# A change to a kernel

A Trainium2 kernel in Tile. Each change is traced through the code before it is run; then its result is given, and at the end why.

## The inputs

From the reference program:

~~~python
D_MODEL = 1024
BATCH = 1
SEQ = 1024
DEPTH = 1
CTX_LEN = 256
GRID_W = 64
MIX_WIDTH = D_MODEL
LRU_WIDTH = MIX_WIDTH // 2
LRU_BLOCK = 64
LRU_HEADS = LRU_WIDTH // LRU_BLOCK
LRU_C = 8.0
SSD_INNER = MIX_WIDTH - LRU_WIDTH
SSD_HEAD_DIM = 64
SSD_HEADS = SSD_INNER // SSD_HEAD_DIM
SSD_GROUPS = 2
SSD_HPG = SSD_HEADS // SSD_GROUPS
SSD_STATE = 128
SSD_CHUNK = 128
SSD_XBC = SSD_INNER + 2 * SSD_GROUPS * SSD_STATE
SSD_DT = 2 * SSD_HEADS
CONV_K = 4
CONV_LEFT = 1
D_FF = 4 * D_MODEL
N_SCAN_COLS = LRU_WIDTH + SSD_XBC + SSD_DT
N_IN_COLS = N_SCAN_COLS + LRU_WIDTH + SSD_INNER
N_MOD = 6
EPS = 1e-6
kernel_name = 'hybrid_rglru_ssd_prefix_dit_block'
~~~

The reference program's inputs, by name, type and shape:

~~~text
x: float32 [1, 1024, 1024]
c: float32 [1, 1024]
ctx: float32 [1, 256, 1024]
c_ctx: float32 [1024]
ada_w: float32 [1, 1024, 6144]
ada_b: float32 [1, 6144]
norm1_g: float32 [1, 1024]
norm2_g: float32 [1, 1024]
w_in: float32 [1, 1024, 2576]
lru_conv_w: float32 [1, 4, 512]
lru_conv_b: float32 [1, 512]
lru_wa: float32 [1, 2, 8, 64, 64]
lru_ba: float32 [1, 2, 512]
lru_wx: float32 [1, 2, 8, 64, 64]
lru_bx: float32 [1, 2, 512]
lru_lambda: float32 [1, 2, 512]
ssd_conv_w: float32 [1, 4, 1024]
ssd_conv_b: float32 [1, 1024]
ssd_dt_bias: float32 [1, 2, 8]
ssd_a_log: float32 [1, 2, 8]
ssd_d: float32 [1, 8]
ssd_norm_g: float32 [1, 512]
w_out: float32 [1, 1024, 1024]
mlp_w1: float32 [1, 1024, 4096]
mlp_w2: float32 [1, 4096, 1024]
final_g: float32 [1024]
~~~

## The kernel

This version passes the check below. Parts that the changes do not touch are left out, as marked.

~~~python
from contextlib import ExitStack
import concourse.bass as bass
import concourse.tile as tile
from concourse import mybir
from concourse._compat import with_exitstack
F32 = mybir.dt.float32
F32R = mybir.dt.float32r
AF = mybir.ActivationFunctionType
ALU = mybir.AluOpType
PSUM = bass.MemoryType.PSUM
DRAM = bass.MemoryType.DRAM
P = 128
D = 1024
NK = 8
NT = 8
NCH = 10
L = 1024
LC = 256
LT = L + LC
# ... lines 20 to 27 left out
def kernel_body(
    ctx: ExitStack,
# ... lines 30 to 36 left out
    ada_w: bass.AP,
    ada_b2: bass.AP,
# ... lines 39 to 45 left out
):
    nc = tc.nc
    vec, act, pool, pe = nc.vector, nc.scalar, nc.gpsimd, nc.tensor
    cst = ctx.enter_context(tc.tile_pool(name="cst", bufs=1))
    dram = ctx.enter_context(tc.tile_pool(name="dram", bufs=1, space=DRAM))
    psm = ctx.enter_context(tc.tile_pool(name="psm", bufs=4, space=PSUM))
    psa = ctx.enter_context(tc.tile_pool(name="psa", bufs=2, space=PSUM))
    pst = ctx.enter_context(tc.tile_pool(name="pst", bufs=2, space=PSUM))
    def mm_ps(name):
        return psm.tile([P, 512], F32, tag="mm", name=name)
    def a_ps(name):
        return psa.tile([P, 512], F32, tag="a", name=name)
    def t_ps(name):
# ... lines 59 to 66 stand in the diff
    x1_dram = dram.tile([NT, P, D], F32, name="x1_dram")
    fmv = cst.tile([P, V_N], F32, name="fmv")
    nc.sync.dma_start(fmv, fmv_in)
    c5 = cst.tile([P, 4, P], F32, name="c5")
    nc.sync.dma_start(c5, cst_in[:, 0:4, :])
    rowv = cst.tile([P, R_N], F32, name="rowv")
    ident, tri_le, tri_ge = c5[:, 0, :], c5[:, 1, :], c5[:, 2, :]
    eps = cst.tile([P, 1], F32, name="eps")
    vec.memset(eps, EPS)
    ones = cst.tile([P, P], F32, name="ones")
    vec.memset(ones, 1.0)
# ... lines 78 to 80 left out
    def tab(out_, in_, func, **kw):
        ins = act.activation(out_, in_, func, **kw).ins
        if last_tab[0] is not None:
            tc.add_manual_dep(
                ins,
                last_tab[0].name,
                mybir.DependencyInfo(mybir.DependencyClass.NoSync, mybir.DependencyReason.DATA),
                reason="activation table order",
            )
        last_tab[0] = ins
    def split(hi, lo, src):
        act.copy(hi, src)
        vec.tensor_sub(lo, src, hi.bitcast(F32))
    def softplus(out_, v, n, tmp):
        w, s, q = (tmp[:, j * n : (j + 1) * n] for j in range(3))
        act.activation(w, v, AF.Abs)
        tab(w, w, AF.Exp, scale=-1.0)
        vec.tensor_scalar(s, w, 2.0, None, ALU.add)
        vec.reciprocal(s, s)
        vec.tensor_tensor(s, s, w, ALU.mult)
        vec.tensor_tensor(w, s, s, ALU.mult)
        vec.tensor_scalar(q, w, 1.0 / 19.0, None, ALU.mult)
        for m in (17, 15, 13, 11, 9, 7, 5, 3):
            vec.scalar_tensor_tensor(q, q, 1.0 / m, w, ALU.add, ALU.mult)
        vec.scalar_tensor_tensor(q, q, 1.0, s, ALU.add, ALU.mult)
        vec.tensor_scalar(w, v, 0.0, None, ALU.max)
# ... lines 107 to 119 stand in the diff
            return wp.tile([P, 1056], F32, tag="raw", name=name, bufs=2)
        def load_split(src, n, name, scale=None, quads=2):
            res = []
            for q in range(quads):
                raw = raw_tile(f"{name}r{q}")[:, : 4 * n]
                nc.sync.dma_start(raw, src[:, 4 * q * n : 4 * (q + 1) * n])
                if scale is not None:
                    rv = raw.rearrange("p (k m) -> p k m", k=4)
                    vec.tensor_tensor(rv, rv, scale.unsqueeze(1).to_broadcast([P, 4, n]), ALU.mult)
                for r in range(2):
                    hi = wp.tile([P, 528], F32R, tag="whi", name=f"{name}h{q}{r}")[:, : 2 * n]
                    lo = wp.tile([P, 528], F32R, tag="wlo", name=f"{name}l{q}{r}")[:, : 2 * n]
                    split(hi, lo, raw[:, 2 * r * n : 2 * (r + 1) * n])
                    for t in range(2):
                        res.append((hi[:, t * n : (t + 1) * n], lo[:, t * n : (t + 1) * n]))
            return res
        sil = cst.tile([P, 16], F32, name="sil")
        tab(sil, fmv[:, V_C : V_C + 16], AF.Silu)
        silr = cst.tile([P, 8, 4], F32R, name="silr")
        sv = sil.rearrange("p (k v) -> p k v", v=2)
        vec.tensor_copy(silr[:, :, 0:2], sv)
        vec.tensor_sub(silr[:, :, 2:4], sv, silr[:, :, 0:2].bitcast(F32))
        def half_split(raw, name):
            res = []
            for r in range(2):
                hi = wp.tile([P, 528], F32R, tag="whi", name=f"{name}h{r}")[:, :512]
                lo = wp.tile([P, 528], F32R, tag="wlo", name=f"{name}l{r}")[:, :512]
                split(hi, lo, raw[:, r * 512 : (r + 1) * 512])
                res.append((hi, lo))
            return res
        xt = [None] * NCH
        def load_x(i):
            t = blk(f"xt{i}")
            src = x[i * P : (i + 1) * P, :] if i < NT else cx[(i - NT) * P : (i - NT + 1) * P, :]
            nc.sync.dma_start(t[:, :D], src)
# ... lines 155 to 158 left out
        def norm_x(g):
            lo_i, hi_i = groups[g]
            for i in range(lo_i, hi_i):
                junk = blk(f"sq{i}")
                act.activation(junk[:, :D], xt[i][:, :D], AF.Square, accum_out=ss[:, i : i + 1])
            tab(rs[:, lo_i:hi_i], ss[:, lo_i:hi_i], AF.Sqrt, bias=eps, scale=1.0 / D)
            vec.reciprocal(rs[:, lo_i:hi_i], rs[:, lo_i:hi_i])
            for i in range(lo_i, hi_i):
                vec.tensor_scalar(xt[i][:, :D], xt[i][:, :D], rs[:, i : i + 1], None, ALU.mult)
# ... lines 168 to 171 left out
        for k in range(NK):
            for hf in range(2):
                raw = blk(f"ada1r{k}{hf}")
                nc.sync.dma_start(raw[:, :1024], ada_w[k * P : (k + 1) * P, hf * 1024 : (hf + 1) * 1024])
                for n, parts in enumerate(half_split(raw, f"ada1{k}{hf}")):
                    for j, w in enumerate(parts):
                        pe.matmul(
                            pr[2 * hf + n][:4, :],
# ... lines 180 to 182 left out
                            stop=(k == NK - 1 and j == 1),
                        )
            if k == 1:
                norm_x(0)
                xnt.extend(blk(f"xnt{j}") for j in range(4))
                for kk in range(NK):
                    pt = t_ps(f"px{kk}")
                    for i in range(4):
                        pe.transpose(pt[:, i * P : (i + 1) * P], xt[i][:, kk * P : (kk + 1) * P], ident)
                    vec.tensor_copy(xnt[kk // 2][:, (kk % 2) * 512 : (kk % 2) * 512 + 512], pt)
# ... lines 193 to 195 left out
        tri = wp.tile([P, 512], F32, tag="mtmp", name="tri", bufs=2)
# ... lines 197 to 199 left out
        ptm = t_ps("ptm")
        for n in range(4):
            rows = wp.tile([P, 512], F32, tag="mtmp", name=f"rows{n}", bufs=2)
            (vec.tensor_copy if n % 2 else act.copy)(rows[:4, :], pr[n][:4, :])
# ... lines 204 to 212 left out
        vec.tensor_tensor(
# ... lines 214 to 216 left out
            ALU.add,
        )
        gsc = cst.tile([P, 8, 2], F32, name="gsc")
        vec.scalar_tensor_tensor(
            gsc,
            mod1[:, 8:16, :],
            1.0,
            fmv[:, V_N1 : V_N1 + 8].unsqueeze(2).to_broadcast([P, 8, 2]),
            ALU.add,
# ... lines 226 to 232 stand in the diff
            return tuple(t[:, o * P : (o + 1) * P] for t in ag[g][k])
        def modulate(hi, lo, src, n, scale, bias, tmp, k):
            act.activation(hi, src, AF.Identity, bias=bias, scale=scale)
            vec.tensor_scalar(tmp[:, :n], src, scale, bias, ALU.mult, ALU.add)
            (pool if k % 2 else vec).tensor_tensor(lo, tmp[:, :n], hi.bitcast(F32), ALU.subtract)
        def norm1_group(g):
# ... lines 239 to 241 left out
            for k in range(NK):
                if g == 0:
                    pt = xnt[k // 2][:, (k % 2) * 512 : (k % 2) * 512 + 512]
                else:
                    pt = t_ps(f"pt{g}{k}")
                    for i in range(lo_i, hi_i):
                        pe.transpose(
                            pt[:, (i - lo_i) * P : (i - lo_i + 1) * P], xt[i][:, k * P : (k + 1) * P], ident
                        )
                tmp = wp.tile([P, 512], F32, tag="mtmp", name=f"mt{g}{k}", bufs=2)
                modulate(
                    ag[g][k][0],
                    ag[g][k][1],
                    pt[:, :n],
# ... lines 256 to 261 left out
        def in_proj(wt, evac, name, ctx_too):
            for pi, (a, b) in enumerate(PIECES[: 3 if ctx_too else 2]):
                ps = mm_ps(f"{name}p{pi}")
                n = b - a
                for k in range(NK):
                    wh, wl = wt[k]
                    hh, hl = ag[pi][k]
                    pe.matmul(ps[:, :n], wh, hh, start=(k == 0), stop=False)
                    pe.matmul(ps[:, :n], wh, hl, start=False, stop=False)
                    pe.matmul(ps[:, :n], wl, hh, start=False, stop=(k == NK - 1))
                evac(pi, a, n, ps)
        def pad_tile(name):
            t = blk(name)
# ... lines 275 to 279 left out
        def conv(u, src, w, b):
            act.activation(u[:, :NU], src[:, 0:NU], AF.Identity, bias=b, scale=w[:, 0:1])
            for k in range(1, 4):
                vec.scalar_tensor_tensor(
                    u[:, :NU], src[:, k : k + NU], w[:, k : k + 1], u[:, :NU], ALU.mult, ALU.add
# ... lines 285 to 288 left out
        def lru_params():
            vec.tensor_scalar(nlam, fmv[:, V_LAM : V_LAM + 8], -1.0, None, ALU.mult)
            softplus(negcl, nlam, 8, blk("spl"))
            vec.tensor_scalar(halfcl, negcl, 4.0, None, ALU.mult)
            vec.tensor_scalar(negcl, negcl, -8.0, None, ALU.mult)
        def lru_in(f, wt):
            lxp = pad_tile(f"lxp{f}")
            dst = lxp[:, 1:1025].rearrange("p (r c) -> p c r", c=64)
            def evac(pi, a, n, ps):
                if pi < 2:
                    act.copy(dst[:, 32 * pi : 32 * pi + 32, :], ps.rearrange("p (c r) -> p c r", r=16))
                else:
                    act.copy(lxp[:, 1027:1283], ps[:, :n])
            in_proj(wt, evac, f"lx{f}", True)
            return lxp
        def lru(f, lxp):
            u = blk(f"u{f}")
            conv(u, lxp, fmv[:, V_LCW + 4 * f : V_LCW + 4 * f + 4], fmv[:, V_LCB + f : V_LCB + f + 1])
            uh, ul = blk(f"uh{f}", F32R), blk(f"ul{f}", F32R)
            nu = 1282
# ... lines 309 to 316 stand in the diff
            for d in range(2):
                col = 2 * f + d
                for g, dst in ((0, rr), (1, ii)):
                    gt = blk(f"g{f}{d}{g}")
                    wsl = slice((2 * d + g) * P, (2 * d + g + 1) * P)
                    bias = fmv[:, (V_BA, V_BX)[g] + col : (V_BA, V_BX)[g] + col + 1]
                    for a, b, o in upieces:
                        n = b - a
                        ps = a_ps(f"gp{f}{d}{g}{o}")
                        pe.matmul(ps[:, :n], gh[:, wsl], uh[:, a:b], start=True, stop=False)
                        pe.matmul(ps[:, :n], gh[:, wsl], ul[:, a:b], start=False, stop=False)
                        pe.matmul(ps[:, :n], gl[:, wsl], uh[:, a:b], start=False, stop=True)
                        tab(gt[:, o : o + n], ps[:, :n], AF.Sigmoid, bias=bias)
                    dst.append(gt)
            for d in range(2):
                col = 2 * f + d
                aa = blk(f"a{f}{d}")
                tab(aa[:, :LT], rr[d][:, :LT], AF.Exp, scale=negcl[:, col : col + 1])
                tab(rr[d][:, :LT], rr[d][:, :LT], AF.Tanh, scale=halfcl[:, col : col + 1])
                aas.append(aa)
            for d in range(2):
                tab(rr[d][:, :LT], rr[d][:, :LT], AF.Sqrt)
            for d in range(2):
                r, iu, aa = rr[d], ii[d], aas[d]
                vec.tensor_tensor(iu[:, :L], iu[:, :L], u[:, :L], ALU.mult)
                vec.tensor_tensor(iu[:, L:LT], iu[:, L:LT], u[:, 1026:1282], ALU.mult)
                vec.scalar_tensor_tensor(r[:, :LT], aa[:, :LT], 1.0, r[:, :LT], ALU.add, ALU.mult)
                vec.tensor_tensor(r[:, :LT], r[:, :LT], iu[:, :LT], ALU.mult)
                h = iu
                if d == 0:
                    vec.tensor_tensor_scan(h[:, L:LT], aa[:, L:LT], r[:, L:LT], 0.0, op0=ALU.mult, op1=ALU.add)
                    vec.tensor_tensor_scan(
                        h[:, :L], aa[:, :L], r[:, :L], h[:, LT - 1 : LT], op0=ALU.mult, op1=ALU.add
                    )
                else:
                    vec.tensor_tensor_scan(
                        h[:, LT - 1 :: -1],
                        aa[:, LT - 1 :: -1],
                        r[:, LT - 1 :: -1],
                        0.0,
                        op0=ALU.mult,
                        op1=ALU.add,
                    )
                hs.append(h)
            vec.tensor_tensor(hs[0][:, :L], hs[0][:, :L], hs[1][:, :L], ALU.add)
            nc.sync.dma_start(y_dram[f], hs[0][:, :L])
        dtr = cst.tile([P, NCH, 16], F32, name="dtr")
        def zd_half(hf, wt):
            for i in range(NT):
                ps = mm_ps(f"zd{hf}{i}")
                for k in range(NK):
                    wh, wl = wt[k]
                    hh, hl = tok(k, i)
# ... lines 370 to 376 stand in the diff
                    nc.sync.dma_start(z_dram[i, :, 0:248], zt[:, 16:264])
                else:
                    nc.sync.dma_start(z_dram[i, :, 248:512], zt)
            if hf == 0:
                for i in (8, 9):
                    ps = mm_ps(f"zdc{i}")
                    for k in range(NK):
# ... lines 384 to 387 left out
                        pe.matmul(ps[:, :16], hl, wh[:, :16], start=False, stop=(k == NK - 1))
                    vec.tensor_copy(dtr[:, i, :], ps[:, :16])
        def ssd_in(j, wt, ctx_too):
# ... lines 391 to 393 left out
            def evac(pi, a, n, ps):
                o = 1 + a if pi < 2 else 1027
                act.copy(xp[:, o : o + n], ps[:, :n])
            in_proj(wt, evac, f"xb{j}", ctx_too)
            return xp
        def ssd_conv(j, xp):
            v = blk(f"v{j}")
            conv(v, xp, fmv[:, V_SCW + 4 * j : V_SCW + 4 * j + 4], fmv[:, V_SCB + j : V_SCB + j + 1])
            tab(v[:, :1282], v[:, :1282], AF.Silu)
            return v
        def ccol(c):
            return c * P if c < NT else 1026 + (c - NT) * P
        b_fm, b_tm, c_fm = [None, None], [None, None], [None, None]
        x_tm = []
        def ssd_b(g, v):
            b_fm[g] = v
            bt = blk(f"btm{g}")
            for c0, c1 in ((0, 4), (4, 8), (8, 10)):
                pt = t_ps(f"bt{g}{c0}")
                for c in range(c0, c1):
                    pe.transpose(pt[:, (c - c0) * P : (c - c0 + 1) * P], v[:, ccol(c) : ccol(c) + P], ident)
                act.copy(bt[:, c0 * P : c1 * P], pt[:, : (c1 - c0) * P])
            b_tm[g] = bt
        def ssd_x(f, v):
            if f == 0:
                x_tm.extend(blk(f"xtm{j}") for j in range(5))
            for c0, c1 in ((0, 4), (4, 8), (8, 10)):
                pt = t_ps(f"xt{f}{c0}")
                for c in range(c0, c1):
                    pe.transpose(pt[:, (c - c0) * P : (c - c0 + 1) * P], v[:, ccol(c) : ccol(c) + P], ident)
                for c in range(c0, c1, 2):
                    dst = x_tm[c // 2][:, :1024].rearrange("p (j m) -> p j m", j=2)[:, :, f * P : (f + 1) * P]
                    src = pt[:, (c - c0) * P : (c - c0 + 2) * P].rearrange("p (j m) -> p j m", j=2)
                    act.copy(dst, src)
        def xtm(c):
            return x_tm[c // 2][:, (c % 2) * 512 : (c % 2) * 512 + 512]
        cbt = [None, None]
        cbd = cst.tile([P, NT, 2], F32, name="cbd")
        def ssd_cb(g):
            cb = blk(f"cb{g}")
            for c0 in (0, 4):
                ps = t_ps(f"cb{g}{c0}")
                for c in range(c0, c0 + 4):
                    pe.matmul(
                        ps[:, (c - c0) * P : (c - c0 + 1) * P],
# ... lines 439 to 461 left out
        kap = cst.tile([P, NT, 8], F32, name="kap")
# ... lines 463 to 489 left out
        def bc64(ap8):
            return ap8.unsqueeze(2).to_broadcast([P, 8, 64])
        def h64(ap512):
            return ap512.rearrange("p (h m) -> p h m", h=8)
        def ssd_state(d, c, prev, dst):
            xw = sp.tile([P, 512], F32, tag="xw", name=f"xw{d}{c}", bufs=1)
            vec.tensor_tensor(h64(xw), h64(xtm(c)), bc64(dec[:, d, c, :]), ALU.mult)
            ps = a_ps(f"st{d}{c}")
            for g in range(2):
                pe.matmul(
                    ps[:, g * 256 : (g + 1) * 256],
                    b_tm[g][:, c * P : (c + 1) * P],
                    xw[:, g * 256 : (g + 1) * 256],
                    start=True,
                    stop=True,
                )
            if prev is None:
                vec.tensor_copy(dst, ps)
            else:
                vec.tensor_tensor(h64(dst), h64(prev), bc64(etot[:, d, c, :]), ALU.mult)
                vec.tensor_tensor(dst, dst, ps, ALU.add)
        def m_group(c, g):
            sg = a_ps(f"sg{c}{g}")
            for d in range(2):
                hs = slice(8 * d + 4 * g, 8 * d + 4 * g + 4)
                for part, src in ((0, a_hi), (1, a_lo)):
                    zt = sp.tile([P, 512], F32R, tag="zz", name=f"z{c}{g}{d}{part}", bufs=2)
                    dst = zt.rearrange("p (h l) -> p h l", h=4)
                    pool.affine_select(
                        dst,
                        src[:, c, hs].bitcast(F32).unsqueeze(2).to_broadcast([P, 4, P]),
# ... lines 521 to 526 left out
                    pe.matmul(
                        sg,
                        (gt_r, lt_r)[d],
                        zt,
# ... lines 531 to 533 left out
            dd = sp.tile([P, 4, P], F32, tag="dd", name=f"dd{c}{g}", bufs=1)
# ... lines 535 to 543 left out
            gm = sp.tile([P, 4, P], F32, tag="gm", name=f"gm{c}{g}", bufs=2)
            tab(gm.rearrange("p h l -> p (h l)"), sg, AF.Exp)
            for h in range(4):
                vec.scalar_tensor_tensor(
                    gm[:, h, :],
                    dd[:, h, :],
                    dtv[:, c, 8 + 4 * g + h : 8 + 4 * g + h + 1],
                    gm[:, h, :],
                    ALU.add,
                    ALU.mult,
                )
            cb = cbt[g][:, c * P : (c + 1) * P].unsqueeze(1).to_broadcast([P, 4, P])
# ... lines 556 to 562 stand in the diff
                for h in range(4):
                    hh = 4 * g + h
                    pe.matmul(
                        yd[:, hh * 64 : (hh + 1) * 64],
                        gm[:, h, :],
                        xtm(c)[:, hh * 64 : (hh + 1) * 64],
# ... lines 569 to 576 stand in the diff
                    pe.matmul(
                        yo[:, g * 256 : (g + 1) * 256],
                        c_fm[g][:, c * P : (c + 1) * P],
                        prev[:, g * 256 : (g + 1) * 256],
# ... lines 581 to 604 stand in the diff
                    pv = t_ps(f"pv{n}{hf}")
                    pe.matmul(pv, ones, acc[:, hf * 512 : (hf + 1) * 512], start=True, stop=True)
                    act.copy(gb[0:1, hf * 512 : (hf + 1) * 512], pv[0:1, :])
                nc.sync.dma_start((g1_dram if n == 0 else g2_dram), gb[0:1, :D])
            else:
                pv = t_ps(f"pv{n}")
                for j in range(8):
                    pe.matmul(pv[:, j : j + 1], acc[:, j * P : (j + 1) * P], ones[:, 0:1], start=True, stop=True)
                vec.tensor_copy(mod2[:, n - 1, :], pv[:, :8])
                if n == 2:
# ... lines 615 to 624 stand in the diff
        wts = {}
        def fetch(step):
            if step >= len(wl_order):
                return
            kind, j = wl_order[step]
            if kind == "zd":
                wts[step] = load_split(w_zd[j], 264, f"wz{j}")
            else:
                wts[step] = load_split(w_fm[fm_index[(kind, j)]], 128, f"w{kind}{j}")
        fetch(0)
        norm1_group(0)
        norm_x(1)
        norm_x(2)
        fetch(1)
# ... lines 639 to 649 stand in the diff
            elif kind == "zd":
                zd_half(j, wts[step])
                nxt = ssd_dt if j == 0 else None
            elif kind == "B":
                xp = ssd_in(4 + j, wts[step], True)
                nxt = lambda j=j, xp=xp: ssd_b(j, ssd_conv(4 + j, xp))
            elif kind == "C":
                xp = ssd_in(6 + j, wts[step], False)
                def nxt(j=j, xp=xp):
                    c_fm[j] = ssd_conv(6 + j, xp)
                    ssd_cb(j)
            elif kind == "X":
# ... lines 662 to 690 stand in the diff
                dtv[:, :NT, 8 + 4 * g : 12 + 4 * g],
                cbd[:, :, g].unsqueeze(2).to_broadcast([P, NT, 4]),
                ALU.mult,
            )
# ... lines 695 to 766 stand in the diff
                        rs2[:, c, g : g + 1],
                        rowv[:, R_NG + g * 256 : R_NG + (g + 1) * 256],
                        ALU.mult,
                        ALU.mult,
# ... lines 771 to 781 stand in the diff
                if half == 0:
                    hi, lo = (t[:, i * P : (i + 1) * P] for t in cat_l[k])
                else:
                    hi = cat_s[i][:, k * P : (k + 1) * P]
                    lo = cat_s[i][:, 512 + k * P : 512 + (k + 1) * P]
                wh, wl = wt[k]
                pe.matmul(ps, hi, wh, start=(k == 0), stop=False)
                pe.matmul(ps, hi, wl, start=False, stop=False)
                pe.matmul(ps, lo, wh, start=False, stop=(k == 3))
        for q in range(4):
# ... lines 792 to 804 stand in the diff
        nc.sync.dma_start(g_bc, g1_dram[0].partition_broadcast(P))
        x1 = []
        for i in range(NT):
            t = xp_.tile([P, D], F32, name=f"x1_{i}")
            nc.sync.dma_start(t, x1_dram[i])
            x1.append(t)
        ss1 = cst.tile([P, NT], F32, name="ss1")
        rs1 = cst.tile([P, NT], F32, name="rs1")
        for q in range(4):
            cs = slice(q * 256, (q + 1) * 256)
            nxt_w = None
            if q < 3:
                cn = slice((q + 1) * 256, (q + 2) * 256)
                nxt_w = load_split(w_out[q + 1, :, 1024:], 256, f"ws{q + 1}", scale=g_bc[:, cn], quads=1)
            for i in range(NT):
                ps = mm_ps(f"ws{q}{i}")
                wo_mm(ps[:, :256], q, i, wq, 1)
                vec.tensor_tensor(x1[i][:, cs], x1[i][:, cs], ps[:, :256], ALU.add)
                if q == 3:
                    junk = xp_.tile([P, 1024], F32, tag="junk", name=f"x1j{i}", bufs=1)
                    act.activation(junk, x1[i], AF.Square, accum_out=ss1[:, i : i + 1])
                    tab(rs1[:, i : i + 1], ss1[:, i : i + 1], AF.Sqrt, bias=eps, scale=1.0 / D)
                    vec.reciprocal(rs1[:, i : i + 1], rs1[:, i : i + 1])
            wq = nxt_w
        cctx.close()
        wctx.close()
        mp = mctx.enter_context(tc.tile_pool(name="mp", bufs=1, side="right", reuse_waits="tile"))
        h2 = []
        for k in range(NK):
            h2.append((mp.tile([P, L], F32R, name=f"h2h{k}"), mp.tile([P, L], F32R, name=f"h2l{k}")))
        for hf in range(2):
            xn = []
            for i in range(4 * hf, 4 * hf + 4):
                t = mp.tile([P, D], F32, tag="hid", name=f"xn{i}", bufs=6)
                vec.tensor_scalar(t, x1[i], rs1[:, i : i + 1], None, ALU.mult)
                xn.append(t)
            for k in range(NK):
                pt = t_ps(f"h2t{hf}{k}")
                for i in range(4):
                    pe.transpose(pt[:, i * P : (i + 1) * P], xn[i][:, k * P : (k + 1) * P], ident)
                tmp = mp.tile([P, 512], F32, tag="mtmp", name=f"m2t{hf}{k}", bufs=2)
                c0 = hf * 512
                modulate(
                    h2[k][0][:, c0 : c0 + 512],
                    h2[k][1][:, c0 : c0 + 512],
                    pt,
                    512,
                    gsc2[:, k : k + 1],
                    mod2[:, 0, k : k + 1],
# ... lines 854 to 857 left out
        acc = x1
        fg_bc = xp_.tile([P, D], F32, tag="junk", name="fg_bc", bufs=1)
        nc.sync.dma_start(g_bc, g2_dram[0].partition_broadcast(P))
        nc.sync.dma_start(fg_bc, fg_in.partition_broadcast(P))
        def mlp_w(ft):
            r1 = mp.tile([P, 1024], F32, tag="raw", name=f"w1r{ft}", bufs=2)
# ... lines 864 to 867 left out
            r2 = mp.tile([P, 1024], F32, tag="raw", name=f"w2r{ft}", bufs=2)
# ... lines 869 to 871 left out
            for s in range(2):
                w2h.append(mp.tile([P, 512], F32R, tag="w2h", name=f"w2h{ft}{s}", bufs=6))
                w2l.append(mp.tile([P, 512], F32R, tag="w2l", name=f"w2l{ft}{s}", bufs=6))
                split(w2h[s][:, :512], w2l[s][:, :512], r2[:, s * 512 : (s + 1) * 512])
            return w1h, w1l, w2h, w2l
        def mlp1(ft, w1h, w1l):
            hh = mp.tile([P, L], F32R, tag="hid", name=f"hh{ft}", bufs=6)
            hl = mp.tile([P, L], F32R, tag="hid", name=f"hl{ft}", bufs=6)
            for hf in range(2):
                cs = slice(hf * 512, (hf + 1) * 512)
# ... lines 882 to 887 left out
                r = mp.tile([P, 512], F32, tag="mtmp", name=f"r{ft}{hf}", bufs=2)
# ... lines 889 to 909 left out
        def finish(i):
            xr = mp.tile([P, D], F32, tag="xr", name=f"xr{i}", bufs=2)
# ... lines 912 to 914 left out
            vec.scalar_tensor_tensor(xr, acc[i], rsf[:, i : i + 1], fg_bc, ALU.mult, ALU.mult)
            nc.sync.dma_start(out[i * P : (i + 1) * P, :], xr[:, :D])
        prev = None
        for c in range(NF // 2):
            wv, hid = [], []
            for t in range(2):
                w = mlp_w(2 * c + t)
                wv.append(w)
                hid.append(mlp1(2 * c + t, w[0], w[1]))
            if prev is not None:
# ... lines 925 to 927 left out
def _layout(i):
    import numpy as np
    f = np.float32
    asc = np.ascontiguousarray
    def fm(v):
        return np.asarray(v).reshape(-1, P).T
    g = {k: np.asarray(v) for k, v in i.items()}
    a = {}
    a["x"] = asc(g["x"][0].reshape(16, 64, D).transpose(1, 0, 2).reshape(L, D))
    a["cx"] = asc(g["ctx"][0])
    cc = np.stack([g["c"][0], g["c_ctx"]], 1).reshape(8, P, 2).transpose(1, 0, 2).reshape(P, 16)
    per_f = lambda v, nf: v.reshape(-1, nf, P).transpose(2, 1, 0).reshape(P, -1)
    a["fmv"] = asc(
        np.concatenate(
            [
                cc,
                fm(g["ada_b"][0]),
# ... lines 945 to 957 left out
    a["row"] = asc(
        np.concatenate(
            [g["ssd_dt_bias"].reshape(-1), g["ssd_a_log"].reshape(-1), g["ssd_d"][0], g["ssd_norm_g"][0]]
        )
    )
    a["fg"] = asc(g["final_g"])
    r = np.arange(P)
    a["cst"] = asc(
# ... lines 966 to 969 left out
                r[:, None] >= r[None, :],
                r[:, None] % 2 == r[None, :],
                r[:, None] > r[None, :],
                r[:, None] < r[None, :],
            ],
            1,
        ).astype(f)
    )
    a["ada_w"] = asc(g["ada_w"][0])
# ... lines 979 to 985 stand in the diff
    gw = np.zeros((4, P, 2, 2, P), f)
    for gi, nm in enumerate(("lru_wa", "lru_wx")):
        for d in range(2):
            for h in range(8):
                s = (h % 2) * 64
                gw[h // 2, s : s + 64, d, gi, s : s + 64] = g[nm][0, d, h]
    a["gate_w"] = asc(gw.reshape(4, P, 512))
    a["w_out"] = asc(np.stack([kt(g["w_out"][0][:, q * 256 : (q + 1) * 256]) for q in range(4)]))
    a["w1"] = asc(np.stack([kt(g["mlp_w1"][0][:, q * P : (q + 1) * P]) for q in range(32)]))
    a["w2"] = asc(g["mlp_w2"][0].reshape(32, P, D))
    return a
def kernel(**inputs):
# ... lines 998 to 1004 left out
    for name, a in _layout(inputs).items():
        arrays[f"in_{name}_dram"] = a
        args.append(
            nc.dram_tensor(f"in_{name}_dram", a.shape, _mybir.dt.from_np(a.dtype), kind="ExternalInput").ap()
        )
    args.append(nc.dram_tensor("out_0_dram", (L, D), F32, kind="ExternalOutput").ap())
# ... lines 1011 to 1014 left out
    return _np.ascontiguousarray(y.reshape(64, 16, D).transpose(1, 0, 2)).reshape(1, L, D)
~~~

## The check

Each version is built for the chip and then run in the instruction-level simulator with its race detector on. The run must end, and the outputs must be finite and agree with the reference within bounds. A version can fail by a data race, a semaphore race, a deadlock, NaN or inf, wrong values, a read of memory that it has not written, or a refusal by the build. The simulator fills memory that was never written with NaN and refuses most reads of bytes that still belong to an earlier tile. Tile gives a tile its slot at its first write; tiles of one tag take their slots in the order in which the code first writes them, while other ready work may be reordered; a deadlock over slots is found when the kernel is built.

## Change 1, to the kernel above

~~~diff
--- before.py
+++ after.py
@@ -59,8 +59,6 @@
         return pst.tile([P, 512], F32, tag="t", name=name)
     z_dram = dram.tile([NT, P, 512], F32, name="z_dram")
     y_dram = dram.tile([4, P, L], F32, name="y_dram")
-    pb_dram = dram.tile([NT, P, 512], F32, name="pb_dram")
-    ys_dram = dram.tile([NT, P, 512], F32, name="ys_dram")
     lg_dram = dram.tile([4, P, L], F32, name="lg_dram")
     g1_dram = dram.tile([1, D], F32, name="g1_dram")
     g2_dram = dram.tile([1, D], F32, name="g2_dram")
@@ -107,13 +105,10 @@
         vec.scalar_tensor_tensor(out_, q, 2.0, w, ALU.mult, ALU.add)
     with ExitStack() as mctx:
         wctx, hctx, cctx, sctx = ExitStack(), ExitStack(), ExitStack(), ExitStack()
-        xctx, lctx = ExitStack(), ExitStack()
-        wp = wctx.enter_context(tc.tile_pool(name="wp", bufs=6, side="right", reuse_waits="tile"))
+        wp = wctx.enter_context(tc.tile_pool(name="wp", bufs=5, side="right", reuse_waits="tile"))
         hp = hctx.enter_context(tc.tile_pool(name="hp", bufs=14, reuse_waits="tile"))
         actx = ExitStack()
         ap_ = actx.enter_context(tc.tile_pool(name="ap", bufs=1, side="right", reuse_waits="tile"))
-        apc = xctx.enter_context(tc.tile_pool(name="apc", bufs=1, side="right", reuse_waits="tile"))
-        lp = lctx.enter_context(tc.tile_pool(name="lp", bufs=1, side="right", reuse_waits="tile"))
         def blk(name, dt=F32):
             return hp.tile([P, BLK], dt, tag="b", name=name)
         def raw_tile(name):
@@ -226,7 +221,7 @@
             ALU.mult,
         )
         ag = []
-        for pl, g, n in ((ap_, 0, 512), (ap_, 1, 512), (apc, 2, LC)):
+        for pl, g, n in ((ap_, 0, 512), (ap_, 1, 512), (ap_, 2, LC)):
             ag.append([tuple(pl.tile([P, n], F32R, name=f"a{w}{g}{k}") for w in "hl") for k in range(NK)])
         def tok(k, i):
             g, o = (i // 4, i % 4) if i < NT else (2, i - NT)
@@ -309,8 +304,8 @@
             split(uh[:, :nu], ul[:, :nu], u[:, :nu])
             graw = raw_tile(f"graw{f}")[:, :512]
             nc.sync.dma_start(graw, gate_w[f])
-            gh = lp.tile([P, 512], F32R, tag="gh", name=f"gh{f}", bufs=1)
-            gl = lp.tile([P, 512], F32R, tag="gl", name=f"gl{f}", bufs=1)
+            gh = wp.tile([P, 512], F32R, tag="gh", name=f"gh{f}", bufs=1)
+            gl = wp.tile([P, 512], F32R, tag="gl", name=f"gl{f}", bufs=1)
             split(gh, gl, graw)
             upieces = ((0, 512, 0), (512, 1024, 512), (1026, 1282, 1024))
             rr, ii, aas, hs = [], [], [], []
@@ -370,7 +365,7 @@
                     pe.matmul(ps[:, :264], hh, wh, start=(k == 0), stop=False)
                     pe.matmul(ps[:, :264], hh, wl, start=False, stop=False)
                     pe.matmul(ps[:, :264], hl, wh, start=False, stop=(k == NK - 1))
-                zt = wp.tile([P, 264], F32, tag="zt", name=f"zt{hf}{i}", bufs=2)
+                zt = wp.tile([P, 512], F32, tag="zt", name=f"zt{hf}{i}", bufs=3)[:, :264]
                 act.copy(zt, ps[:, :264])
                 if hf == 0:
                     vec.tensor_copy(dtr[:, i, :], zt[:, :16])
@@ -556,7 +551,7 @@
             vec.tensor_tensor(gm, gm, cb, ALU.mult)
             return gm
         ss2 = cst.tile([P, NT, 2], F32, name="ss2")
-        def y_chunk(c, prev_f, prev_b, sz, yv, t):
+        def y_chunk(c, prev_f, prev_b, sz, yv):
             yd = t_ps(f"yd{c}")
             for g in range(2):
                 gm = m_group(c, g)
@@ -569,8 +564,10 @@
                         start=True,
                         stop=True,
                     )
-            vec.tensor_tensor(h64(t), h64(xtm(c)), bc64(kap[:, c, :]), ALU.mult)
-            vec.tensor_tensor(yv, yd, t, ALU.add)
+            tt = blk(f"yt{c}")
+            t2 = tt[:, 0:512]
+            vec.tensor_tensor(h64(t2), h64(xtm(c)), bc64(kap[:, c, :]), ALU.mult)
+            vec.tensor_tensor(yv, yd, t2, ALU.add)
             for d, prev in ((0, prev_f), (1, prev_b)):
                 yo = a_ps(f"yo{c}{d}")
                 for g in range(2):
@@ -581,24 +578,31 @@
                         start=True,
                         stop=True,
                     )
+                t = tt[:, (1 - d) * 512 : (1 - d) * 512 + 512]
                 vec.tensor_tensor(h64(t), h64(yo), bc64(eacs[:, d, c, :]), ALU.mult)
                 vec.tensor_tensor(yv, yv, t, ALU.add)
             vec.tensor_tensor(yv, yv, sz, ALU.mult)
             for g in range(2):
-                junk = t[:, g * 256 : (g + 1) * 256]
+                junk = tt[:, g * 256 : (g + 1) * 256]
                 act.activation(
                     junk, yv[:, g * 256 : (g + 1) * 256], AF.Square, accum_out=ss2[:, c, g : g + 1]
                 )
         mod2 = cst.tile([P, 2, 8], F32, name="mod2")
         gsc2 = cst.tile([P, 8], F32, name="gsc2")
-        def ada2(n):
-            acc = blk(f"aacc{n}")[:, :D]
-            vec.memset(acc, 0.0)
-            nc.sync.dma_start(acc[0:1, :], ada_b2[n : n + 1, :])
-            for k in range(NK):
-                raw = raw_tile(f"ada2r{n}{k}")[:, :D]
-                nc.sync.dma_start(raw, ada_w[k * P : (k + 1) * P, (2 + n) * D : (3 + n) * D])
+        aaccs = {}
+        def ada2(unit):
+            n, k = unit // NK, unit % NK
+            if k == 0:
+                aaccs[n] = blk(f"aacc{n}")[:, :D]
+                vec.memset(aaccs[n], 0.0)
+                nc.sync.dma_start(aaccs[n][0:1, :], ada_b2[n : n + 1, :])
+            acc = aaccs[n]
+            raw = raw_tile(f"ada2r{n}{k}")[:, :D]
+            nc.sync.dma_start(raw, ada_w[k * P : (k + 1) * P, (2 + n) * D : (3 + n) * D])
+            with tc.high_priority():
                 vec.scalar_tensor_tensor(acc, raw, sil[:, 2 * k : 2 * k + 1], acc, ALU.mult, ALU.add)
+            if k < NK - 1:
+                return
             if n in (0, 3):
                 gb = blk(f"gb{n}")
                 for hf in range(2):
@@ -615,10 +619,21 @@
                     vec.scalar_tensor_tensor(
                         gsc2, mod2[:, 1, :], 1.0, fmv[:, V_N2 : V_N2 + 8], ALU.add, ALU.mult
                     )
+        def lru_gate(f):
+            ge, yl = blk(f"ge{f}"), blk(f"yl{f}")
+            nc.sync.dma_start(ge[:, :L], lg_dram[f])
+            nc.sync.dma_start(yl[:, :L], y_dram[f])
+            tab(ge[:, :L], ge[:, :L], AF.Gelu_apprx_tanh)
+            vec.tensor_tensor(
+                ge[:, :L].rearrange("p (c r) -> p c r", r=16),
+                yl[:, :L].rearrange("p (r c) -> p c r", c=64),
+                ge[:, :L].rearrange("p (c r) -> p c r", r=16),
+                ALU.mult,
+            )
+            nc.sync.dma_start(y_dram[f], ge[:, :L])
         wl_order = [("lx", f) for f in range(4)]
-        wl_order += [("zd", 0), ("zd", 1)]
+        wl_order += [("zd", 0), ("zd", 1)] + [("lg", f) for f in range(4)]
         wl_order += [("B", 0), ("C", 0), ("B", 1), ("C", 1)] + [("X", f) for f in range(4)]
-        wl_order += [("lg", f) for f in range(4)]
         fm_index = {}
         for n_, (kind, j) in enumerate([w for w in wl_order if w[0] != "zd"]):
             fm_index[(kind, j)] = n_
@@ -639,11 +654,11 @@
         norm1_group(1)
         norm1_group(2)
         lru_params()
-        lxps, ges = {}, {}
+        lxps = {}
         xps = {}
-        pend = [None]
-        def run_step(step):
-            kind, j = wl_order[step]
+        pend = None
+        ada_units = {st: range(4 * i, 4 * i + 4) for i, st in enumerate(range(10, 18))}
+        for step, (kind, j) in enumerate(wl_order):
             if kind == "lx":
                 lxps[j] = lru_in(j, wts[step])
                 nxt = lambda j=j: lru(j, lxps[j])
@@ -662,29 +677,32 @@
                 xp = ssd_in(j, wts[step], True)
                 nxt = lambda j=j, xp=xp: ssd_x(j, ssd_conv(j, xp))
             else:
-                ge = blk(f"ge{j}")
-                def evac(pi, a, n, ps, ge=ge):
-                    act.copy(ge[:, a : a + n], ps[:, :n])
+                def evac(pi, a, n, ps):
+                    t = wp.tile([P, 512], F32, tag="zt", name=f"lgt{j}{pi}", bufs=3)
+                    act.copy(t, ps)
+                    nc.sync.dma_start(lg_dram[j, :, a : a + n], t)
                 in_proj(wts[step], evac, f"lg{j}", False)
-                ges[j] = ge
-                def nxt(j=j):
-                    if j % 2:
-                        for jj in (j - 1, j):
-                            tab(ges[jj][:, :L], ges[jj][:, :L], AF.Gelu_apprx_tanh)
-                            nc.sync.dma_start(lg_dram[jj], ges[jj][:, :L])
+                nxt = None
             fetch(step + 2)
-            if pend[0] is not None:
-                pend[0]()
-            pend[0] = nxt
-        for step in range(14):
-            run_step(step)
-            if step in (5, 7, 9, 11):
-                ada2((step - 5) // 2)
-        pend[0]()
-        pend[0] = None
-        lctx.close()
-        xctx.close()
+            if pend is not None:
+                pend()
+            pend = nxt
+            for unit in ada_units.get(step, ()):
+                ada2(unit)
+            if 10 <= step < 14:
+                lru_gate(step - 10)
+        pend()
+        actx.close()
+        catp = cctx.enter_context(tc.tile_pool(name="catp", bufs=8, side="right", reuse_waits="tile"))
         sp = sctx.enter_context(tc.tile_pool(name="sp", bufs=1, side="right", reuse_waits="tile"))
+        cat_l = []
+        for f in range(4):
+            gg = blk(f"gg{f}")
+            nc.sync.dma_start(gg[:, :L], y_dram[f])
+            hi = catp.tile([P, L], F32R, tag="cl", name=f"clh{f}")
+            lo = catp.tile([P, L], F32R, tag="cl", name=f"cll{f}")
+            split(hi, lo, gg[:, :L])
+            cat_l.append((hi, lo))
         for g in range(2):
             vec.tensor_tensor(
                 kap[:, :, 4 * g : 4 * g + 4],
@@ -695,72 +713,47 @@
         vec.tensor_tensor(
             kap, kap, rowv[:, R_D : R_D + 8].unsqueeze(1).to_broadcast([P, NT, 8]), ALU.add
         )
-        def pb_load(c):
-            t = sp.tile([P, 512], F32, tag="pb", name=f"pb{c}", bufs=2)
-            nc.sync.dma_start(t, pb_dram[c])
-            return t
-        def st_tile(name):
-            return wp.tile([P, 512], F32, tag="mtmp", name=name, bufs=2)
-        cur = st_tile("sb9")
-        ssd_state(1, 9, None, cur)
-        for c in (8, 7, 6, 5, 4, 3, 2, 1):
-            nxt_s = st_tile(f"sb{c}")
-            ssd_state(1, c, cur, nxt_s)
-            cur = nxt_s
-            nc.sync.dma_start(pb_dram[7 if c == 8 else c - 1], cur)
-        cur = st_tile("sfc8")
-        ssd_state(0, 8, None, cur)
-        nxt_s = st_tile("sfc9")
-        ssd_state(0, 9, cur, nxt_s)
-        cur = nxt_s
-        for c in range(NT):
-            if c % 2 == 0:
-                zb = blk(f"zb{c}")
-                nc.sync.dma_start(
-                    zb[:, :1024].rearrange("p (j m) -> p j m", j=2),
-                    z_dram[c : c + 2].rearrange("j p m -> p j m"),
-                )
-                tab(zb[:, :1024], zb[:, :1024], AF.Silu)
-            o = (c % 2) * 512
-            yb = blk(f"yb{c}")
-            y_chunk(c, cur, pb_load(c), zb[:, o : o + 512], yb[:, 0:512], yb[:, 512:1024])
-            nc.sync.dma_start(ys_dram[c], yb[:, 0:512])
-            if c < NT - 1:
-                nxt_s = st_tile(f"sf{c}")
-                ssd_state(0, c, cur, nxt_s)
-                cur = nxt_s
-        for step in range(14, 18):
-            run_step(step)
-        pend[0]()
-        sctx.close()
-        actx.close()
-        catp = cctx.enter_context(tc.tile_pool(name="catp", bufs=8, side="right", reuse_waits="tile"))
-        cat_l = []
-        for f in range(4):
-            yg, gg = blk(f"yg{f}"), blk(f"gg{f}")
-            nc.sync.dma_start(yg[:, :L], y_dram[f])
-            nc.sync.dma_start(gg[:, :L], lg_dram[f])
-            vec.tensor_tensor(
-                gg[:, :L].rearrange("p (c r) -> p c r", r=16),
-                yg[:, :L].rearrange("p (r c) -> p c r", c=64),
-                gg[:, :L].rearrange("p (c r) -> p c r", r=16),
-                ALU.mult,
-            )
-            hi = catp.tile([P, L], F32R, tag="cl", name=f"clh{f}")
-            lo = catp.tile([P, L], F32R, tag="cl", name=f"cll{f}")
-            split(hi, lo, gg[:, :L])
-            cat_l.append((hi, lo))
+        pbs = [catp.tile([P, 1024], F32, tag="cs", name=f"pb{j}") for j in range(4)]
+        prev_b = [pbs[c // 2][:, (c % 2) * 512 : (c % 2) * 512 + 512] for c in range(NT)]
+        sb0 = wp.tile([P, 512], F32, tag="mtmp", name="sb0", bufs=2)
+        ssd_state(1, 9, None, sb0)
+        ssd_state(1, 8, sb0, prev_b[7])
+        for c in range(7, 0, -1):
+            ssd_state(1, c, prev_b[c], prev_b[c - 1])
+        sf0 = wp.tile([P, 512], F32, tag="mtmp", name="sfc0", bufs=2)
+        ssd_state(0, 8, None, sf0)
+        cur = wp.tile([P, 512], F32, tag="mtmp", name="sfc1", bufs=2)
+        ssd_state(0, 9, sf0, cur)
         cat_s = []
         rs2 = cst.tile([P, NT, 2], F32, name="rs2")
         for hf in range(2):
+            zbs, ybs = [], []
+            for q in (2 * hf, 2 * hf + 1):
+                zb = blk(f"zb{q}")
+                nc.sync.dma_start(
+                    zb[:, :1024].rearrange("p (j m) -> p j m", j=2),
+                    z_dram[2 * q : 2 * q + 2].rearrange("j p m -> p j m"),
+                )
+                tab(zb[:, :1024], zb[:, :1024], AF.Silu)
+                zbs.append(zb)
+            for j, q in enumerate((2 * hf, 2 * hf + 1)):
+                yb = catp.tile([P, 1024], F32, tag="cs", name=f"yb{q}")
+                ybs.append(yb)
+                for c in (2 * q, 2 * q + 1):
+                    o = (c % 2) * 512
+                    y_chunk(c, cur, prev_b[c], zbs[j][:, o : o + 512], yb[:, o : o + 512])
+                    if c < NT - 1:
+                        nxt_s = wp.tile([P, 512], F32, tag="mtmp", name=f"sf{c}", bufs=2)
+                        ssd_state(0, c, cur, nxt_s)
+                        cur = nxt_s
             sl = slice(4 * hf, 4 * hf + 4)
             tab(rs2[:, sl], ss2[:, sl], AF.Sqrt, bias=eps, scale=1.0 / 256)
             vec.reciprocal(rs2[:, sl], rs2[:, sl])
             for c in range(4 * hf, 4 * hf + 4):
-                yb = catp.tile([P, 512], F32, tag="yb", name=f"yr{c}", bufs=2)
-                nc.sync.dma_start(yb, ys_dram[c])
+                o = (c % 2) * 512
+                yb = ybs[(c - 4 * hf) // 2]
                 for g in range(2):
-                    ysl = yb[:, g * 256 : (g + 1) * 256]
+                    ysl = yb[:, o + g * 256 : o + (g + 1) * 256]
                     vec.scalar_tensor_tensor(
                         ysl,
                         ysl,
@@ -771,11 +764,11 @@
                     )
                 pt = t_ps(f"yt{c}")
                 for k in range(4):
-                    pe.transpose(pt[:, k * P : (k + 1) * P], yb[:, k * P : (k + 1) * P], ident)
+                    pe.transpose(pt[:, k * P : (k + 1) * P], yb[:, o + k * P : o + (k + 1) * P], ident)
                 cs = catp.tile([P, 1024], F32R, tag="cs", name=f"cs{c}")
                 split(cs[:, 0:512], cs[:, 512:1024], pt)
                 cat_s.append(cs)
-        g1_bc = catp.tile([P, D], F32, tag="g1", name="g1_bc", bufs=1)
+        g1_bc = sp.tile([P, D], F32, name="g1_bc")
         nc.sync.dma_start(g1_bc, g1_dram[0].partition_broadcast(P))
         def wo_mm(ps, q, i, wt, half):
             for k in range(4):
@@ -792,13 +785,14 @@
             cs = slice(q * 256, (q + 1) * 256)
             wt = load_split(w_out[q, :, :1024], 256, f"wo{q}", scale=g1_bc[:, cs], quads=1)
             for i in range(NT):
-                xr = wp.tile([P, 264], F32, tag="zt", name=f"xr{q}{i}", bufs=2)[:, :256]
+                xr = wp.tile([P, 512], F32, tag="zt", name=f"xr{q}{i}", bufs=3)[:, :256]
                 nc.sync.dma_start(xr, x[i * P : (i + 1) * P, cs])
                 ps = mm_ps(f"wo{q}{i}")
                 wo_mm(ps[:, :256], q, i, wt, 0)
                 vec.tensor_tensor(xr, xr, ps[:, :256], ALU.add)
                 nc.sync.dma_start(x1_dram[i, :, cs], xr)
         wq = load_split(w_out[0, :, 1024:], 256, "ws0", scale=g1_bc[:, 0:256], quads=1)
+        sctx.close()
         hctx.close()
         xp_ = mctx.enter_context(tc.tile_pool(name="xp", bufs=1, reuse_waits="tile"))
         g_bc = xp_.tile([P, D], F32, name="g_bc")
@@ -979,7 +973,7 @@
     a["ada_b2"] = asc(g["ada_b"][0, 2 * D :].reshape(4, D))
     w = g["w_in"][0]
     kt = lambda m: m.reshape(8, P, -1).transpose(1, 0, 2).reshape(P, -1)
-    starts = [0, 128, 256, 384] + [1024, 1280, 1152, 1408] + [512, 640, 768, 896] + [1552, 1680, 1808, 1936]
+    starts = [0, 128, 256, 384] + [1552, 1680, 1808, 1936] + [1024, 1280, 1152, 1408] + [512, 640, 768, 896]
     a["w_fm"] = asc(np.stack([kt(w[:, s : s + P]) for s in starts]))
     zd = np.concatenate([w[:, 1536:1552], w[:, 2064:2576]], 1)
     a["w_zd"] = asc(np.stack([kt(zd[:, :264]), kt(zd[:, 264:])]))
~~~

### Trace

1. The hunks in order.
   - The DRAM tiles `pb_dram` and `ys_dram` go.
   - `wp` drops from `bufs=6` to 5. The pools `apc` and `lp` go. Group 2 of `ag` moves to `ap_`, and `gh`/`gl` move to `wp`.
   - Tag `zt` becomes 3 slots of 512 columns.
   - `y_chunk` takes its scratch from `blk(f"yt{c}")` in tag `b`.
   - `ada2` becomes 32 units, with `aaccs[n]` held across units and one high-priority line.
   - `lru_gate` is new and rewrites `y_dram`. `wl_order` puts `lg` at steps 6 to 9.
   - The step loop gets `ada_units` for steps 10 to 17 and gates at 10 to 13.
   - `catp` opens before `sp`. The backward states `pbs`, the `yb` tiles and the `cs` tiles share tag `cs` (8 slots).
   - `g1_bc` moves to `sp`, and `sctx.close()` moves after `wq`.
   - `starts` is permuted in `_layout`.

2. Weight order. The new order is lx0-3, lg0-3, B0, C0, B1, C1, X0-3, with `zd` skipped by `fm_index`. `starts` gives 0..384, 1552..1936, then 1024, 1280, 1152, 1408, then 512..896. In the old list lg was 1552.., B0 1024, C0 1280, B1 1152 and C1 1408. Each kind keeps its columns.

3. Space on the right side, in bytes per partition. In `wp`, `whi`/`wlo` lose 2·2112 = 4224, `zt` goes from 2·1056 = 2112 to 3·2048 = 6144, and `gh`/`gl` add 4096. The net is +3904. In the step loop `lp`'s 4096 disappears, so that phase shrinks by 192. After the loop, `catp` holds 8·4096 + 8·4096 = 65536, the size of the two `ap_` groups that stood there before. In `sp`, `pb` (4096) leaves and `g1_bc` (4096) enters. That phase grows by 3904, but the old loop phase also held `apc` 16384 and `lp` 4096 on top of 65536. The printed `sp` tags are `xw` 2048, `zz` 4096, `dd` 2048, `gm` 4096 and `g1_bc` 4096, in all 16384. So the later phase is wp_old + 3904 + 65536 + 16384 = wp_old + 85824, below wp_old + 86016. The printed tags fit.

4. `lru_gate`. Who wrote `y_dram[f]` and `lg_dram[f]`? `lru(f)` ends with `nc.sync.dma_start(y_dram[f], hs[0][:, :L])`, and lru(3) runs as pending work at step 4. The `lg` evacuation writes `lg_dram[j, :, a : a + n]` for pieces 0 and 1 at steps 6 to 9. Both precede step 10 in code, and Tile generates the waits on DRAM tiles. The rearrangement pairs match the removed multiply. The later `gg` load reads the rewritten `y_dram`. No fault here.

5. Backward states. `ssd_state(1, 8, sb0, prev_b[7])`, then c=7 writes `prev_b[6]`, and c=1 writes `prev_b[0]`. The old code stored c=8 to 7 and c to c-1. These are the same.

6. Tag `cs`, 8 slots. pb3, pb2, pb1, pb0 take 4, and yb0 and yb1 make 6. cs0 and cs1 make 8. cs2 and cs3 take the slots of pb0 and pb1, last read in chunks 0 to 3. yb2 and yb3 take those of yb0 and yb1. cs4 and cs5 take those of pb2 and pb3, finished at chunk 7. cs6 takes yb2's slot after the transposes of chunk 5. cs7 is first written by `split` from `pt`, after the transposes of chunk 7, which are yb3's last readers. Tag `cs` closes with none spare.

7. `y_chunk` scratch. `t2` is columns 0:512, d=0 uses 512:1024, d=1 uses 0:512 after `yv` has consumed `t2`, and `junk` uses 0:512. Reuse is ordered by Tile's tracking. Tag `mtmp` with 2 slots holds sb0, then sfc0/sfc1, then cur/next, which fits.

8. Tag `b` (`hp`, `bufs=14`) after the loop. b_tm 2, c_fm 2, cbt 2 and x_tm 5 make 11. Two `zb` and one `yt` make 14. This just fits. `gg` comes earlier, one at a time as the slots allow.

9. Tag `b` inside the loop. Does the split `ada2` hold one block too long? Units: step 14 starts n=2 (units 16-19) and step 15 ends it. Step 16 runs units 24-27 and starts n=3 with `vec.memset(aaccs[n], 0.0)`. Step 17 runs 28-31 and ends it. In each step, `ssd_in` writes xp, then `pend()` runs, then the units.
   - Step 14, after pending C1: b_tm 2, c_fm 2, cbt 2 = 6, then xpX0 7 and aacc2 8. b_fm is last needed by `ssd_cb`.
   - Step 15: xpX1 is written. Pending X0 makes vX0 and, after the convolution, frees xpX0. Then x_tm takes 5: 6 + xpX1 + vX0 + 5 + aacc2 = 14. This fits. At the end vX0 and aacc2 are free, leaving 12.
   - Step 16: xpX2 13, vX1 14. This fits. Then xpX1 and vX1 free, leaving 12, and aacc3 makes 13.
   - Step 17: xpX3 is written, 14. Pending X2 calls `v = blk(f"v{j}")` and `conv(v, xp, ...)`. Its first write needs a slot while 11 persistent blocks, xpX2 (its own source), xpX3 and aacc3 hold all 14. It is the fifteenth.

10. Cross-check against the passing order. There X2's convolution ran at step 13 with 11 + xpX2 + xpX3 + vX2 = 14, and `ada2(3)` ran whole at step 11, with 12 + aacc3 + gb3 = 14. The same count gives exactly `bufs=14` for the passing kernel, so it agrees with the constant. The body of `pad_tile` prints `t = blk(name)`. The lines of `ssd_in` that create xp are left out, but its evacuation writes columns up to 1283 of a padded tile in the form `pad_tile` makes, and the agreement at 14 supports it.

11. Can one of the 14 be freed by running other work first?
   - xpX2 is freed only after vX2 is written.
   - xpX3 is read by the conv for X3, whose v is a later first write in tag `b`.
   - x_tm, b_tm, c_fm and cbt are read by `y_chunk` or `ssd_state` after the loop. Their results need x_tm filled from vX2 and vX3.
   - aacc3 needs units 28-31, which the scheduler may move ahead, `raw` tiles included. Its last reader is `pe.matmul(pv, ones, acc[...])` into `t_ps(f"pv{n}{hf}")`. In tag `t` the tiles of `ssd_x(2)`, `t_ps(f"xt{f}{c0}")`, come earlier in the code, and they hold transposes of vX2. First writes in one tag keep code order, so pv waits for xt, xt waits for vX2, vX2 waits for a slot, and aacc3's slot waits for pv.
   
   `tc.high_priority()` covers only the accumulate line and does not change that order. The cycle stands on every schedule.

12. Remaining places. `wp` with 5 `whi` slots: for 128-column weights a fetch makes 4 pairs, so with 5 slots the next fetch fills as earlier ones drain, and `fetch(step + 2)` follows the `in_proj` of the current step. Fetched step+1 holds 4 and step+2 waits for the reads of step+1. Nothing read by step+1's matmuls waits on step+2's later tiles. `g1_bc` is last read by the scale of `ws0`, before `sctx.close()`. `sctx` closes before `cctx`, in stack order.

13. Weighing. Layout, DRAM order, tag `cs` and space close. The one fault is the fifteenth block of tag `b` at step 17, where aacc3 is now live across the convolution of X2. It is certain once xp is a block of tag `b`, and the build would find it while placing slots. The forecast is a deadlock over slots.

Verdict before the run: it deadlocks (chance of passing: 8 in 100).

### Result

The version deadlocked.

~~~text
DeadlockException: Deadlock detected!
Tile xr03_4453 (needed by I-4454, InstDMACopy from kernel.py::789) is waiting for a slot of tag 'zt' of pool 'wp' (bufs=3); all of that tag's slots are held by xr00_4402, xr01_4419, xr02_4436.
Tile z0010_3696 (needed by I-3697, InstTensorScalarAffineSelect from kernel.py::513) is waiting for a slot of tag 'zz' of pool 'sp' (bufs=2); all of that tag's slots are held by z0000_3690, z0001_3693.
Tile dd01_3728 (needed by I-3729, InstTensorScalarAffineSelect from kernel.py::530) is waiting for a slot of tag 'dd' of pool 'sp' (bufs=1); all of that tag's slots are held by dd00_3702.
Tile v2_3496 (needed by I-3497, InstActivation from kernel.py::276) is waiting for a slot of tag 'b' of pool 'hp' (bufs=14); all of that tag's slots are held by aacc3_3399, btm0_2665, btm1_2946, cb0_2817, cb1_3100, v6_2811, v7_3094, xp2_3293, xp3_3414, xtm0_3247, xtm1_3248, xtm2_3249, xtm3_3250, xtm4_3251.
Tile ws0r0_4979 (needed by I-4980, InstDMACopy from kernel.py::120) is waiting for a slot of tag 'raw' of pool 'wp' (bufs=2); all of that tag's slots are held by wo2r0_4685, wo3r0_4832.
Tile wo2h01_4692 (needed by I-4694, InstTensorCopy from kernel.py::90) is waiting for a slot of tag 'whi' of pool 'wp' (bufs=5); all of that tag's slots are held by wo0h00_4394, wo0h01_4398, wo1h00_4541, wo1h01_4545, wo2h00_4688.
If the tiles on a line above must be live at the same time, raise bufs= for their tag or give some of them another tag.
  line 1005, in kernel: with _tile.TileContext(nc) as tc:
~~~

## Trying a fix

Step 9 found it: `v2_3496` waits for tag 'b' (bufs=14), held by `xp2`, `xp3`, `aacc3_3399` and eleven persistent blocks. A repair must finish `aacc3` before X2's convolution; starting the units at step 6 keeps the split and needs no memory.

~~~diff
--- before.py
+++ after.py
@@ -658,5 +658,5 @@
         xps = {}
         pend = None
-        ada_units = {st: range(4 * i, 4 * i + 4) for i, st in enumerate(range(10, 18))}
+        ada_units = {st: range(4 * i, 4 * i + 4) for i, st in enumerate(range(6, 14))}
         for step, (kind, j) in enumerate(wl_order):
             if kind == "lx":
~~~

The last accumulator now ends at step 13, where B1's blocks, `aacc3`, `gb3` and the gate pair total about 11. Step 17 needs 11 + `xp2` + `xp3` + `v2` = 14. The units' `raw` loads now queue behind weight fetches that need the next projection's matmuls; its three pieces fit the four `mm` slots. Space is unchanged. A fault in the later phase, hidden until now, is the main risk, but its slot counts close, so a pass is likely. Chance of passing: 82 in 100.

The patched version passed the check.

The pass bears out the cause: the schedule closes once `aacc3` ends before X2's convolution, and the later phase, until now untested, also passes. The patch cures the fault for the check; the patched version was not run on a chip. The accumulation stays in 32 units of four per step, but gives up its place beside steps 14 to 17. The word "must" above was too strict: finishing `aacc3` first is a repair that keeps tag 'b' at 14 slots, and the message itself names two others, a larger `bufs` or another tag, if there is space for them. No other place needs mending for the check. The pass tests the hunks together, so none is proven alone.

## Why change 1 failed

The deciding rule is the check's own: tiles of one tag are first written in code order. No priority or reordering can therefore carry the last reader of `aacc3` past the `xt` tiles in tag `t`, and the build refuses.

In the passing kernel, `ada2(3)` ran whole after step 11. Its blocks were gone before the first write of `v2`, which protected tag `b` at its limit of 14.

On a chip. The build stops while the instructions are being ordered, so no program exists and nothing reaches a chip.

The trace in hindsight. The forecast was right. Step 9 decided it with the count of tag `b`, and step 11 closed the escape through tag `t`. Step 10 rested on left-out lines of `ssd_in` for xp being a block of tag `b`; the message settles that. The space sum of step 3 and the `cs` count of step 6 recount correctly, and the patched version, which leaves both as they were, passes. Step 9 did not count the `ge` and `yl` blocks of `lru_gate` at steps 10 to 13. The message shows no wait there, and they fit in the patched version too, where `aacc3` and `gb3` stand beside them at step 13.

To carry over. When work that ran whole between steps is split into units across them, recount the shared tag at each step with the accumulator counted as live, and check whether its last reader stands, in another tag's order, behind a tile that needs the waiting one.
